# A change to a kernel

A Trainium2 kernel in Tile. Each change is traced through the code before it is run; then its result is given, and at the end why.

## The inputs

From the reference program:

~~~python
D_MODEL = 2048
BATCH = 1
SEQ = 256
DEPTH = 1
ATT_HEADS = 16
ATT_KV_HEADS = 2
HEAD_DIM = 64
ATT_WIDTH = ATT_HEADS * HEAD_DIM
KV_WIDTH = ATT_KV_HEADS * HEAD_DIM
GROUP = ATT_HEADS // ATT_KV_HEADS
WINDOW = 128
BLOCK = 128
ROT_DIM = HEAD_DIM // 4
ROPE_THETA = 500000.0
HG_HEADS = 8
HG_EXPAND = 128
HG_HEAD_V = 128
HG_F_WIDTH = HG_HEADS * HG_EXPAND
HG_V_WIDTH = HG_HEADS * HG_HEAD_V
CHUNK = 64
N_LB = DEPTH + 1
FFN_HIDDEN = ((8 * D_MODEL // 3 + 255) // 256) * 256
N_MOD = 6
IN_COLS = ATT_WIDTH + 2 * KV_WIDTH + 2 * HG_F_WIDTH + 2 * HG_V_WIDTH + 2 * D_MODEL
EPS = 1e-6
DEPTH_2 = 2
N_MIXERS = 2
GRID_W = 64
N_META = 16
NORM_EPS = 1e-6
ATTN_HEADS = 16
ATTN_KV_HEADS = 8
ATTN_GROUP = ATTN_HEADS // ATTN_KV_HEADS
ATTN_HEAD_DIM = 128
ATTN_WIDTH = ATTN_HEADS * ATTN_HEAD_DIM
ATTN_KV_WIDTH = ATTN_KV_HEADS * ATTN_HEAD_DIM
ATTN_IN = 2 * ATTN_WIDTH + 2 * ATTN_KV_WIDTH
Q_BLOCK = 128
ROPE_THETA_2 = 10000.0
ROPE_AXIS_DIM = ATTN_HEAD_DIM // 2
GLA_HEADS = 4
def setup_inputs(seed=0):
    out = dict(first_inputs(seed))
    for name, value in second_inputs(seed + 1).items():
        if name != "x":
            out[name + "_2"] = value
    return out
def setup_inputs(seed=0):
    import zlib
    import numpy as np
    out = dict(_drawn_inputs(seed))
    spreads = {}
    factors = {'hg_lower_bounds': 2.785,
     'attn_q_norm_2': 8.0,
     'attn_k_norm_2': 8.0,
     'gla_o_norm_2': 26.086,
     'post_norm_2': 2.746}
    for name, (base, spread) in spreads.items():
        noise = np.random.default_rng([zlib.crc32(name.encode()), seed]).standard_normal(out[name].shape)
        drawn = base * np.exp(spread * noise) if base else spread * noise
        out[name] = __import__('jax').numpy.asarray(drawn.astype(out[name].dtype))
    for name, factor in factors.items():
        out[name] = (out[name] * factor).astype(out[name].dtype)
    return out
~~~

## The kernel

This version passes the check below. Parts that the changes do not touch are left out, as marked.

~~~python
from contextlib import ExitStack
import concourse.bass as bass
import concourse.tile as tile
from concourse import mybir
from concourse._compat import with_exitstack
F32 = mybir.dt.float32
F32R = mybir.dt.float32r
I32 = mybir.dt.int32
U8 = mybir.dt.uint8
AF = mybir.ActivationFunctionType
ALU = mybir.AluOpType
AX = mybir.AxisListType
PSUM = bass.MemoryType.PSUM
D = 2048
S = 256
META = 16
T2 = S + META
KT = D // 128
HID = 5632
FGROUPS = [16, 16, 12]
CW = 1024
KG = [2, 2, 4, 4, 4]
G1 = 28
GF = 6
G2 = 6
TF = S + 2
LAG2 = 2
NSLOT = 22
NT1 = 13
NT2 = 4
NRAW = 5
NHOLD = 5
NSPLIT = 3
_VCOLS = {}
# ... lines 35 to 40 left out
NVEC = _n
_FCOLS = {}
# ... lines 43 to 47 left out
NFC = _n
NUC = 8 * 128 + 64
def _tile_chunks(ap, nk):
    kc = nk if nk <= 8 else nk // 2
    return [ap[:, k0 * 128:(k0 + kc) * 128] for k0 in range(0, nk, kc)]
# ... lines 53 to 76 left out
def body(ctx, tc, a, out, dbg=None):
    nc = tc.nc
    ctx.enter_context(tc.manual_schedule())
    cst = ctx.enter_context(tc.tile_pool(name="cst", bufs=1))
    wraw = ctx.enter_context(tc.tile_pool(name="wraw", bufs=NRAW))
    whp = ctx.enter_context(tc.tile_pool(name="whp", bufs=NSPLIT))
    wlp = ctx.enter_context(tc.tile_pool(name="wlp", bufs=NSPLIT))
    sm = ctx.enter_context(tc.tile_pool(name="sm", bufs=4))
    slp = ctx.enter_context(tc.tile_pool(name="slp", bufs=NSLOT))
    t1p = ctx.enter_context(tc.tile_pool(name="t1p", bufs=NT1))
    t2p = ctx.enter_context(tc.tile_pool(name="t2p", bufs=NT2))
    ps = ctx.enter_context(tc.tile_pool(name="ps", bufs=8, space=PSUM))
    def bank(name):
        return ps.tile([128, 512], F32, tag="b", name=name)
    def slot(name, dt=F32):
        return slp.tile([128, 4 * T2], dt, tag="s", name=name)
    def slot4(name, dt=F32):
        return slot(name, dt)[:, :4 * S].rearrange("p (a t) -> p a t", a=4)
    def tiles(name, n, T, dt=F32):
        sl = {}
        class Lazy:
            def __getitem__(self, i):
                if i // 4 not in sl:
                    sl[i // 4] = slot(f"{name}{i // 4}", dt)
                return sl[i // 4][:, (i % 4) * T:(i % 4 + 1) * T]
            def two(self, i):
                return sl[i // 4][:, (i % 4) * T:(i % 4 + 2) * T].rearrange(
                    "p (a t) -> p a t", a=2)
        return Lazy()
    def t1(name="t1", T=S):
        return t1p.tile([128, T2], F32, tag="t", name=name)[:, :T]
    def t2(name="t2", n=2, T=S):
        return t2p.tile([128, 2 * T2], F32, tag="t", name=name)[:, :n * T].rearrange(
            "p (a t) -> p a t", a=n)
    def small(name, n):
        return sm.tile([128, n], F32, tag=name, name=name)
    tt = nc.vector.tensor_tensor
    stt = nc.vector.scalar_tensor_tensor
    ts = nc.vector.tensor_scalar
    act = nc.scalar.activation
    def dump(name, ap):
        if dbg and name in dbg:
            nc.sync.dma_start(out=dbg[name], in_=ap)
    vec = cst.tile([128, NVEC], F32, name="vec")
    fc = cst.tile([128, NFC], F32, name="fc")
    uc = cst.tile([128, NUC], U8, name="uc")
    nc.scalar.dma_start(out=vec, in_=a["vec"])
    nc.scalar.dma_start(out=fc, in_=a["fc"])
    def load_x():
        xs = [slot("x") for _ in range(KT // 4)]
        for i, t in enumerate(xs):
            nc.sync.dma_start(out=t, in_=a["xt"][i])
        return [xs[k // 4][:, (k % 4) * T2:(k % 4 + 1) * T2] for k in range(KT)]
    x = load_x()
    def V(name, i=0, n=1):
        o, w = _VCOLS[name]
        return vec[:, o + i:o + i + n]
    def C(name, i=0, n=None):
        o, w = _FCOLS[name]
        n = w - i if n is None else n
        return fc[:, o + i:o + i + n]
    ident = C("ident")
    ones = C("ones")
    identr = cst.tile([128, 128], F32R, name="identr")
    maskr = cst.tile([128, 2 * 128], F32R, name="maskr")
    hh = [cst.tile([128, T2], F32R, name=f"hh{k}") for k in range(KT)]
    hl = [cst.tile([128, T2], F32R, name=f"hl{k}") for k in range(KT)]
    mod = cst.tile([128, 6 * KT], F32, name="mod")
    ada2 = cst.tile([128, 1], F32, name="ada2")
    gcol = cst.tile([128, 4, KT], F32, name="gcol")
    r2 = cst.tile([128, T2], F32, name="r2")
    plan = _plan(a)
    raws, splits = {}, {}
    ptr = dict(dma=0, hi=0, lo=0, use=0)
    def dma_chunks(upto):
        while ptr["dma"] < min(upto, len(plan)):
            i = ptr["dma"]
            n = plan[i].shape[1]
            raws[i] = wraw.tile([128, CW], F32, tag="raw", name="raw")
            nc.sync.dma_start(out=raws[i][:, :n], in_=plan[i])
            ptr["dma"] += 1
    def split_hi(upto):
        while ptr["hi"] < min(upto, len(plan)):
            i = ptr["hi"]
            n = plan[i].shape[1]
            dma_chunks(i + 1)
            wh = whp.tile([128, CW], F32R, tag="wh", name="wh")
            nc.scalar.copy(wh[:, :n], raws[i][:, :n])
            splits[i] = [wh, None]
            ptr["hi"] += 1
    def split_lo(upto):
        while ptr["lo"] < min(upto, len(plan)):
            i = ptr["lo"]
            n = plan[i].shape[1]
            split_hi(i + 1)
            wl = wlp.tile([128, CW], F32R, tag="wl", name="wl")
            tt(out=wl[:, :n], in0=raws.pop(i)[:, :n], in1=splits[i][0][:, :n].bitcast(F32),
               op=ALU.subtract)
            splits[i][1] = wl
            ptr["lo"] += 1
    def next_chunk():
        i = ptr["use"]
        ptr["use"] += 1
        split_lo(i + 1)
        split_hi(i + NSPLIT)
        return splits.pop(i)
    def later_chunks():
        i = ptr["use"]
        split_lo(i + NSPLIT - 1)
        split_hi(i + NSPLIT)
        dma_chunks(i + NSPLIT + 1)
    def mm3(o, wh, wl, xh, xl, first, last, skip=False):
        kw = dict(skip_group_check=True) if skip else {}
        nc.tensor.matmul(o, lhsT=wh, rhs=xh, start=first, stop=False, **kw)
        nc.tensor.matmul(o, lhsT=wh, rhs=xl, start=False, stop=False, **kw)
        nc.tensor.matmul(o, lhsT=wl, rhs=xh, start=False, stop=last, **kw)
    bg = []
    st_ = dict(credit=0.0, quota=0.0, rate=0.0)
    def spawn(gen, name=None):
        bg.append((name, gen))
    def advance(item):
        try:
            return next(item[1])
        except StopIteration:
            bg.remove(item)
            return 0.0
    def bg_step(budget, width=14):
        st_["credit"] = min(st_["credit"] + budget, 2.5)
        for item in list(bg)[:width]:
            if st_["credit"] <= 0:
                break
            st_["credit"] -= advance(item)
        st_["quota"] = min(st_["quota"] + st_["rate"], 4.0)
        if st_["quota"] >= 1.0:
            st_["quota"] -= 1.0
            st_["credit"] -= later_step()
    done = set()
    def until(*keys):
        while any(k not in done for k in keys):
            yield 0.0
    held = dict(n=0, most=NHOLD)
    def acquire(n):
        while held["n"] + n > held["most"]:
            yield 0.0
        held["n"] += n
    def release(n):
        held["n"] -= n
    def finish(*names):
        while any(n in names for n, _ in bg):
            bg_step(2.0, 8)
    def run(nk, hi, lo, T, evac, n):
        acc = bank("acc")
        kc = nk if nk <= 8 else nk // 2
        for k0 in range(0, nk, kc):
            wh, wl = next_chunk()
            for kk in range(kc):
                ks = slice(kk * 128, (kk + 1) * 128)
                k = k0 + kk
                mm3(acc[:, :T], wh[:, ks], wl[:, ks], hi(k), lo(k), k == 0, k == nk - 1)
            later_chunks()
            budget = kc * T * 3 / 2400.0 - kc * 128 / 960.0 - 0.07
            if k0 + kc == nk:
                budget -= evac(n, acc[:, :T]) or 0.0
            bg_step(budget)
    def rsqrt(v, r, t):
        ts(out=t.bitcast(I32), in0=v.bitcast(I32), scalar1=1, scalar2=None,
           op0=ALU.arith_shift_right)
        ts(out=r.bitcast(I32), in0=t.bitcast(I32), scalar1=-1, scalar2=0x5F3759DF,
           op0=ALU.mult, op1=ALU.add)
        for _ in range(3):
            stt(out=t, in0=r, scalar=-0.5, in1=v, op0=ALU.mult, op1=ALU.mult)
            tt(out=t, in0=t, in1=r, op=ALU.mult)
            stt(out=r, in0=t, scalar=1.5, in1=r, op0=ALU.add, op1=ALU.mult)
    def blocks(T):
        return [(o, min(128, T - o)) for o in range(0, T, 128)]
    def mean_eps(v, src, T, w, width):
        nf = T // 128 * w
        ts(out=v[:, :nf], in0=src[:, :nf], scalar1=1.0 / width, scalar2=1e-6, op0=ALU.mult,
           op1=ALU.add)
        m = T % 128
        if m:
            ts(out=v[:m, nf:nf + w], in0=src[:m, nf:nf + w], scalar1=1.0 / width, scalar2=1e-6,
               op0=ALU.mult, op1=ALU.add)
    def rstd_rows(acc, T, width):
        bl = blocks(T)
        n = len(bl)
        st = bank("st")
        v, r, w = small("rv", 4), small("rr", 4), small("rw", 4)
        for i, (o, m) in enumerate(bl):
            nc.tensor.matmul(st[:m, i:i + 1], lhsT=acc[:, o:o + m], rhs=ones[:, 0:1], start=True,
                             stop=True)
        if T % 128:
            nc.vector.memset(v, 1.0)
        mean_eps(v, st, T, 1, width)
        rsqrt(v[:, :n], r[:, :n], w[:, :n])
        dg = t2("dg", 3, 128)
        for i, (o, m) in enumerate(bl):
            ts(out=dg[:m, i, :m], in0=ident[:m, :m], scalar1=r[:m, i:i + 1], scalar2=None,
               op0=ALU.mult)
        yield 1.3
        rb = bank("rb")
        for i, (o, m) in enumerate(bl):
            nc.tensor.matmul(rb[:, o:o + m], lhsT=ones[:m, :], rhs=dg[:m, i, :m], start=True,
                             stop=True)
        return rb
    def now(gen):
        while True:
            try:
                next(gen)
            except StopIteration as e:
                return e.value
    def rstd_heads(ss, nh, T, back=True):
        bl = blocks(T)
        c = t1("rc", T)[:nh]
        nc.scalar.copy(c, ss[:nh, :T])
        yield 0.0
        qt = bank("qt")
        v, r, w = small("hv", 24), small("hr", 24), small("hw", 24)
        n = len(bl) * nh
        if T % 128:
            nc.vector.memset(v[:, :n], 1.0)
        for i, (o, m) in enumerate(bl):
            nc.tensor.transpose(qt[:m, i * nh:(i + 1) * nh], c[:, o:o + m], ident[:nh, :nh])
        mean_eps(v, qt, T, nh, 128)
        rsqrt(v[:, :n], r[:, :n], w[:, :n])
        yield 1.0
        if not back:
            return r
        bk = bank("rbk")
        for i, (o, m) in enumerate(bl):
            nc.tensor.transpose(bk[:nh, o:o + m], r[:m, i * nh:(i + 1) * nh], ident[:m, :m])
        c = t1("rc", T)[:nh]
        nc.scalar.copy(c, bk[:nh, :T])
        yield 0.0
        return c
    def pair(hi, lo, t, scale=None):
        if scale is None:
            nc.scalar.copy(hi, t)
        else:
            nc.scalar.mul(hi, t, scale)
        yield 0.0
        pair_lo(hi, lo, t, scale)
        yield 0.34
    def pair_lo(hi, lo, t, scale=None):
        if scale is None:
            tt(out=lo, in0=t, in1=hi.bitcast(F32), op=ALU.subtract)
        else:
            stt(out=lo, in0=t, scalar=scale, in1=hi.bitcast(F32), op0=ALU.mult, op1=ALU.subtract)
    ada_raw = []
    ada_todo = []
    def modv(s, j, n=1):
        return mod[:, s * KT + j:s * KT + j + n]
    def unit_first(j0, g):
        def view(t):
            return t[:, :2 * KT].rearrange("p (s j) -> p s j", s=2)[:, :, j0:j0 + g].rearrange(
                "p s (b q) -> p s b q", b=2)
        return dict(w=g * 64, view=view, j0=j0, g=g)
    def ada_take():
        return wraw.tile([128, CW], F32, tag="raw", name="araw")
    def ada_load(take=ada_take):
        if ada_todo:
            u, k = ada_todo.pop(0)
            raw = take()
            cs = slice(u["j0"] * 128, (u["j0"] + u["g"]) * 128)
            nc.sync.dma_start(out=raw[:, :4 * u["w"]].rearrange("p (s d) -> p s d", s=2),
                              in_=a["w_ada"][k][:, :, cs])
            ada_raw.append((u, k, raw))
    def ada_use():
        u, k, raw = ada_raw.pop(0)
        w = u["w"]
        if k == 0:
            u["bank"] = bank("ada")
        for i in range(4):
            nc.tensor.matmul(u["bank"][32 * i:32 * i + 32, :w],
                             lhsT=V("c", k).to_broadcast([128, 32]),
                             rhs=raw[:, i * w:(i + 1) * w], start=(k == 0), stop=(k == KT - 1),
                             skip_group_check=True)
        return u if k == KT - 1 else None
# ... lines 355 to 371 left out
    def later_load():
        if later_todo:
            s, j, half = later_todo.pop(0)
            raw = wraw.tile([128, CW], F32, tag="raw", name="araw")
            nc.sync.dma_start(out=raw, in_=a["w_adat"][(s - 2) * KT + j, :,
                                                       half * CW:(half + 1) * CW])
            later_raw.append((s, j, half, raw))
    def later_use():
        s, j, half, raw = later_raw.pop(0)
# ... lines 381 to 387 left out
        g = {2: (1, "gqm", 0.0), 4: (2, "gpf", 1.0), 5: (3, "gqf", 0.0)}.get(s)
        if g is not None:
            stt(out=gcol[:, g[0], j:j + 1], in0=m, scalar=g[2], in1=V(g[1], j), op0=ALU.add,
                op1=ALU.mult)
    def later_sets(*sets):
        if not cb:
            cb.extend(slot("cb")[:, :CW] for _ in range(2))
            for i in range(2):
                nc.sync.dma_start(
                    out=cb[i], in_=a["c"][i * CW:(i + 1) * CW].partition_broadcast(128))
        later_todo.extend((s, j, h) for s in sets for j in range(KT) for h in range(2))
    def later_step():
        cost = 0.0
        if later_raw:
            later_use()
            cost = 1.3
        later_load()
        return cost
    def later_finish():
        while later_todo or later_raw:
            later_step()
    def shift_columns():
        for j in range(KT):
            nc.scalar.copy(hh[j][:, S:TF], modv(3, j).to_broadcast([128, 2]))
        yield 0.0
        for j in range(KT):
            tt(out=hl[j][:, S:TF], in0=modv(3, j).to_broadcast([128, 2]),
               in1=hh[j][:, S:TF].bitcast(F32), op=ALU.subtract)
            if j % 4 == 3:
                yield 0.3
    R = slice(META, T2)
    P = [slot4(f"P{g}") for g in range(2)]
# ... lines 420 to 423 left out
    def to_tokens(t, dst, key=None):
        vt = bank("vt")
        for b in range(2):
            nc.tensor.transpose(vt[:, b * 128:(b + 1) * 128], t[:, b * 128:(b + 1) * 128], ident)
        nc.scalar.copy(dst, vt[:, :256].rearrange("p (b d) -> p b d", b=2))
        done.add(key)
        yield 0.0
    def first_place(n):
        if n >= 24:
            n -= 24
            return pair_of(qr, n), aq_pair(n)
        kind, g = ((0, 0), (0, 1), (1, 0), (2, 0), (1, 1), (2, 1))[n // 4]
        i = n % 4
        t = (P, qh, ih)[kind][g][:, i:i + 2]
        return t, (f_pair, q_pair, i_pair)[kind](g, i, t)
    def pair_of(tl, n):
        tl[n]
        return tl.two(n)
    def f_pair(g, i, t):
        yield 0.0
        act(out=t, in_=t, func=AF.Sigmoid)
        done.add(("f", g, i))
        yield 0.0
    def q_pair(g, i, t):
        yield 0.0
        th = t2("th")
        act(out=th, in_=t, func=AF.Tanh, scale=0.5)
        yield 0.0
        stt(out=t, in0=th, scalar=1.0, in1=t, op0=ALU.add, op1=ALU.mult)
        done.add(("q", g, i))
        yield 0.6
    def i_pair(g, i, t):
        yield 0.0
        if i == 0:
            vtok[g] = slot(f"vtok{g}")[:, :1024].rearrange("p (h b d) -> p h b d", h=4, b=2)
        yield from to_tokens(t[:, 0], vtok[g][:, i], None)
        yield from to_tokens(t[:, 1], vtok[g][:, i + 1], ("i", g, i))
    def aq_pair(n):
        yield 0.0
        yield from rope1(n, qr[n], qr[n])
        yield from rope1(n + 1, qr[n + 1], qr[n + 1])
    hgn2 = cst.tile([128, 1], F32, name="hgn2")
    gon2 = cst.tile([128, 4], F32, name="gon2")
    hpi = cst.tile([128, 1], F32, name="hpi")
    lbt = cst.tile([128, 5, 8], F32, name="lbt")
# ... lines 469 to 492 left out
    def angles():
# ... lines 494 to 509 left out
        act(out=cos1, in_=trn, func=AF.Sin, scale=-1.0, bias=hpi)
        done.add("angles")
        yield 0.0
    H1 = (lambda k: hh[k][:, :S]), (lambda k: hl[k][:, :S])
    def win(evac, n):
        run(KT, H1[0], H1[1], S, evac, n)
    ohh, ohl = tiles("ohh", 8, S, F32R), tiles("ohl", 8, S, F32R)
    oah, oal = tiles("oah", 8, S, F32R), tiles("oal", 8, S, F32R)
    def hgrn(g):
# ... lines 519 to 528 left out
        S0 = slot("S0")[:, :1024].rearrange("p (h b t) -> p h b t", h=4, b=2)
        nc.gpsimd.memset(S0, 0.0)
        yield 0.8
        act(out=key, in_=Pg, func=AF.Copy, scale=-1.0, bias=1.0)
        act(out=Pg, in_=Pg, func=AF.Ln)
        dump(f"logf{g}", Pg)
        yield 0.0
        def scores(lhs, rhs):
            out_ = []
            for pr in range(2):
                sb = bank("hgs")
                for i in range(4):
                    hd, b = pr * 2 + i // 2, i % 2
                    sl = slice(b * 128, (b + 1) * 128)
                    nc.tensor.matmul(sb[:, i * 128:(i + 1) * 128], lhsT=lhs[:, hd, sl],
                                     rhs=rhs[:, hd, sl], start=True, stop=True)
                out_.append(sb)
            return out_
        def put(lev, banks):
            m = uc[:, lev * 128:(lev + 1) * 128].unsqueeze(1).to_broadcast([128, 4, 128])
            for pr, sb in enumerate(banks):
                nc.vector.copy_predicated(
                    S0[:, pr * 2:pr * 2 + 2].rearrange("p h b t -> p (h b) t"), m,
                    sb.rearrange("p (a t) -> p a t", a=4))
        pend = None
        for lev in range(8):
            h = 1 << lev
            n = 4 * S // (2 * h)
            spl = lambda t: t.rearrange("p a (n two h) -> p (a n) two h", two=2, h=h)
            Pv, qv, kv = spl(Pg), spl(q), spl(key)
            last = Pv[:, :, 0, h - 1:h].to_broadcast([128, n, h])
            if lev:
                pend = (lev - 1, scores(Rt, Rt))
            else:
                pend = (7, scores(key, q))
            Rt = slot4("R")
            Rv = spl(Rt)
            act(out=Rv[:, :, 1, :], in_=Pv[:, :, 1, :], func=AF.Exp)
            if lev:
                tt(out=Rv[:, :, 0, :], in0=last, in1=Pv[:, :, 0, :], op=ALU.subtract)
            yield 0.6
            if lev:
                act(out=Rv[:, :, 0, :], in_=Rv[:, :, 0, :], func=AF.Exp)
            else:
                nc.scalar.copy(Rv[:, :, 0, :], kv[:, :, 0, :])
            put(*pend)
            yield 1.2
            tt(out=Rv[:, :, 1, :], in0=Rv[:, :, 1, :], in1=qv[:, :, 1, :], op=ALU.mult)
            if lev:
                tt(out=Rv[:, :, 0, :], in0=Rv[:, :, 0, :], in1=kv[:, :, 0, :], op=ALU.mult)
            if lev < 7:
                tt(out=Pv[:, :, 1, :], in0=Pv[:, :, 1, :], in1=last, op=ALU.add)
            yield 1.8
        release(2)
        sb = bank("hgx")
        for i in range(4):
            nc.tensor.matmul(sb[:, i * 128:(i + 1) * 128], lhsT=Rt[:, i, 0:128],
                             rhs=Rt[:, i, 128:256], start=True, stop=True)
        SX = key.rearrange("p a t -> p (a t)")[:, :512].rearrange("p (h t) -> p h t", h=4)
        nc.scalar.copy(SX, sb.rearrange("p (h t) -> p h t", h=4))
        yield 0.0
        o_ = Pg
        for pr in range(2):
            ob = bank("oh")
            for i in range(2):
                hd = pr * 2 + i
                o = ob[:, i * S:(i + 1) * S]
                vt = vtok[g][:, hd]
                nc.tensor.matmul(o[:, 0:128], lhsT=vt[:, 0], rhs=S0[:, hd, 0], start=True,
                                 stop=True)
                nc.tensor.matmul(o[:, 128:256], lhsT=vt[:, 0], rhs=SX[:, hd], start=True,
                                 stop=False)
                nc.tensor.matmul(o[:, 128:256], lhsT=vt[:, 1], rhs=S0[:, hd, 1], start=False,
                                 stop=True)
            nc.scalar.mul(o_[:, pr * 2:pr * 2 + 2], ob.rearrange("p (h t) -> p h t", h=2), 0.5)
        sq = slot4("R")
        act(out=sq, in_=o_, func=AF.Square)
        dump(f"oh{g}", o_)
        yield 0.0
        ss = bank("hgq")
        for i in range(4):
            nc.tensor.matmul(ss[:4, :S], lhsT=C("esel", 7 - i, 4), rhs=sq[:, i], start=(i == 0),
                             stop=(i == 3))
        hr = yield from rstd_heads(ss, 4, S)
        for i in range(4):
            rb = bank("hrb")
            nc.tensor.matmul(rb[:, :S], lhsT=ident[:4, i:i + 1].to_broadcast([4, 128]), rhs=hr,
                             start=True, stop=True)
            tt(out=o_[:, i], in0=rb[:, :S], in1=o_[:, i], op=ALU.mult)
            yield 0.34
        ohs[g] = o_
        done.add(("hgrn", g))
    ohs = {}
    def hg_gate(hd, t):
        while hd // 4 not in ohs:
            yield 0.0
        stt(out=t, in0=t, scalar=1.0, in1=ohs[hd // 4][:, hd % 4], op0=ALU.add, op1=ALU.mult)
        yield 0.34
        yield from pair(ohh[hd], ohl[hd], t, hgn2)
    def rope1(n, t, dst):
        yield from until("angles")
        pq = bank("pq")
        nc.tensor.matmul(pq[:, :S], lhsT=C("perm1"), rhs=t, start=True, stop=True)
        u = t1()
        tt(out=u, in0=pq[:, :S], in1=sin1, op=ALU.mult)
        tt(out=t, in0=t, in1=cos1, op=ALU.mult)
        tt(out=dst, in0=t, in1=u, op=ALU.add)
        done.add(("rope", n))
        yield 1.0
    def evac_rope1(n, p):
        t = t1()
        nc.scalar.copy(t, p)
        spawn(rope1(n, t, qr[n] if n < 8 else kr), "rope")
    def evac_av(n, p):
        t = t1()
        nc.scalar.copy(t, p)
        spawn(to_tokens(t, vat.rearrange("p (b d) -> p b d", b=2), "vat"), "rope")
    att = dict(live=0)
    def two(name, tb):
        if tb:
            return t2(name, 2, 256)
        return t1(name).rearrange("p (a t) -> p a t", a=2)
    def attend1(g, jq):
        yield from until("vat", ("rope", 8), ("rope", 2 * jq), ("rope", 2 * jq + 1))
        while att["live"] >= 2:
            yield 0.0
        att["live"] += 1
        yield from acquire(2)
        p0 = slice(64 * g, 64 * g + 64)
        sk = V("sink", g * 8 + jq * 2, 2)
        scs = []
        for tb in range(2):
            w = 128 * (tb + 1)
            sc = bank("asc")
            m = maskr[:, 256 - w:].unsqueeze(1).to_broadcast([128, 2, w])
            nc.tensor.matmul(sc[:, :2 * w].rearrange("p (i w) -> p i w", i=2), lhsT=identr, rhs=m,
                             start=True, stop=False)
            for i in range(2):
                nc.tensor.matmul(sc[:, i * w:(i + 1) * w],
                                 lhsT=qr[jq * 2 + i][p0, tb * 128:(tb + 1) * 128],
                                 rhs=kr[p0, 0:w], start=False, stop=(i == 1))
            scs.append(sc[:, :2 * w].rearrange("p (i w) -> p i w", i=2))
        mx = small("mx", 24).rearrange("p (b i c) -> p b i c", b=2, i=2)
        for tb in range(2):
            nc.vector.tensor_reduce(out=mx[:, tb, :, 0], in_=scs[tb], axis=AX.X, op=ALU.max)
        for tb in range(2):
            stt(out=mx[:, tb, :, 1], in0=mx[:, tb, :, 0], scalar=0.125, in1=sk, op0=ALU.mult,
                op1=ALU.max)
        for tb in range(2):
            tt(out=mx[:, tb, :, 3], in0=sk, in1=mx[:, tb, :, 1], op=ALU.subtract)
        ts(out=mx[:, :, :, 2], in0=mx[:, :, :, 1], scalar1=-1.0, scalar2=None, op0=ALU.mult)
        yield 1.5
        act(out=mx[:, :, :, 3], in_=mx[:, :, :, 3], func=AF.Exp)
        pr = []
        for tb in range(2):
            sv = two("s", tb)
            for i in range(2):
                act(out=sv[:, i], in_=scs[tb][:, i], func=AF.Exp, scale=0.125,
                    bias=mx[:, tb, i, 2:3], accum_out=mx[:, tb, i, 4:5])
            pr.append(sv)
        release(2)
        yield 0.0
        tt(out=mx[:, :, :, 4], in0=mx[:, :, :, 4], in1=mx[:, :, :, 3], op=ALU.add)
        nc.vector.reciprocal(out=mx[:, :, :, 5], in_=mx[:, :, :, 4])
        yield 0.3
        for tb in range(2):
            for i in range(2):
                nc.scalar.mul(pr[tb][:, i], pr[tb][:, i], mx[:, tb, i, 5:6])
        yield 0.0
        pT = []
        for tb in range(2):
            w = 128 * (tb + 1)
            tp = bank("atp")
            for i in range(2):
                for b in range(tb + 1):
                    c0 = i * w + b * 128
                    nc.tensor.transpose(tp[:, c0:c0 + 128], pr[tb][:, i, b * 128:(b + 1) * 128],
                                        ident)
            pt = two("pt", tb)
            nc.scalar.copy(pt, tp[:, :2 * w].rearrange("p (i w) -> p i w", i=2))
            pT.append(pt)
        yield 0.0
        ob = bank("ao")
        for i in range(2):
            nc.tensor.matmul(ob[p0, i * S:i * S + 128], lhsT=vat[:, p0], rhs=pT[0][:, i],
                             start=True, stop=True)
            for b in range(2):
                nc.tensor.matmul(ob[p0, i * S + 128:i * S + 256],
                                 lhsT=vat[:, b * 128 + p0.start:b * 128 + p0.stop],
                                 rhs=pT[1][:, i, b * 128:(b + 1) * 128], start=(b == 0),
                                 stop=(b == 1))
        for i in range(2):
            nc.scalar.copy(oah[jq * 2 + i][p0], ob[p0, i * S:(i + 1) * S])
        yield 0.0
        for i in range(2):
            pair_lo(oah[jq * 2 + i][p0], oal[jq * 2 + i][p0], ob[p0, i * S:(i + 1) * S])
        att["live"] -= 1
        yield 0.7
    def evac_gh(n, p):
        t = t1("gh")
        act(out=t, in_=p, func=AF.Tanh, scale=0.5)
        spawn(hg_gate(n, t), "hg")
    st = bank("st")
    for k in range(KT):
        sq = t1()
        act(out=sq, in_=x[k][:, R], func=AF.Square)
        nc.tensor.matmul(st[:, :S], lhsT=ones, rhs=sq, start=(k == 0), stop=(k == KT - 1))
    rbs, v, w = t1("rbs"), t1("rv"), t1("rw")
    ts(out=v, in0=st[:, :S], scalar1=1.0 / D, scalar2=1e-6, op0=ALU.mult, op1=ALU.add)
    rsqrt(v, rbs, w)
    units = [unit_first(sum(KG[:i]), g) for i, g in enumerate(KG)]
    ada_todo += [(u, k) for u in units for k in range(KT)]
    take = lambda: slot("araw")[:, :CW]
    def first_h(k):
        hf = hfs[k] = t1("hf")
        stt(out=hf, in0=x[k][:, R], scalar=gcol[:, 0, k:k + 1], in1=rbs, op0=ALU.mult,
            op1=ALU.mult)
        act(out=hh[k][:, :S], in_=hf, func=AF.Identity, bias=modv(0, k))
    def first_lo(k):
        stt(out=hl[k][:, :S], in0=hfs.pop(k), scalar=modv(0, k), in1=hh[k][:, :S].bitcast(F32),
            op0=ALU.add, op1=ALU.subtract)
    hfs = {}
    for _ in range(6):
        ada_load(take)
    for k in range(KT):
        u = ada_use()
        if k < KT - 6:
            ada_load(take)
        else:
            dma_chunks(min(k - KT + 7, 4))
    now(ada_columns(u))
    for _ in range(4):
        ada_load(take)
    for k in range(KG[0]):
        first_h(k)
    for k in range(KG[0]):
        first_lo(k)
    k0 = 0
    for gi, g in enumerate(KG):
        m = 8 // g
        nch = G1 // m
        steps, fin = 0, None
        last = gi == len(KG) - 1
        for c in range(nch):
            wh, wl = next_chunk()
            banks = []
            for i in range(m):
                if i % 2 == 0:
                    banks.append(bank("acc"))
                o = banks[-1][:, i % 2 * S:(i % 2 + 1) * S]
                for kk in range(g):
                    ks = slice((i * g + kk) * 128, (i * g + kk + 1) * 128)
                    mm3(o, wh[:, ks], wl[:, ks], hh[k0 + kk][:, :S], hl[k0 + kk][:, :S],
                        kk == 0 and i % 2 == 0, kk == g - 1, skip=True)
            if c == nch - 2 and not last:
                next(fin)
                for k in range(k0 + g, k0 + g + KG[gi + 1]):
                    first_h(k)
            if c == nch - 1 and not last:
                for k in range(k0 + g, k0 + g + KG[gi + 1]):
                    first_lo(k)
            later_chunks()
            for i, p in enumerate(banks):
                dst, then = first_place(c * m + i * 2)
                p = p.rearrange("p (a t) -> p a t", a=2)
                if gi == 0:
                    nc.scalar.copy(dst, p)
                else:
                    tt(out=dst, in0=p, in1=dst, op=ALU.add)
                if last:
                    spawn(then, "first")
            while not last and steps < min(KT, -(-KT * (c + 1) // (nch - 2))):
                u = ada_use()
                ada_load(take)
                steps += 1
                if u:
                    fin = ada_columns(u)
                    next(fin)
            if last:
                bg_step(0.8)
                if c == 8:
                    spawn(hgrn(0), "hg")
            if gi == 2:
                if c == 0:
                    later_constants()
                if c == 1:
                    spawn(angles(), "ang")
                bg_step(0.8)
        k0 += g
    later_sets(2, 4, 3)
    st_["rate"] = 0.65
    spawn(hgrn(1), "hg")
    for n in range(G1 - 24, 9):
        win(evac_rope1, n)
    win(evac_av, 0)
    for g in range(2):
        for jq in range(4):
            spawn(attend1(g, jq), "att")
    gat = tiles("gat", 2 * KT, S)
    def evac_gate(n, p):
        act(out=gat[n], in_=p, func=AF.Tanh, scale=0.5)
    def proj(n):
        y2 = []
        for oph, opl in ((oah, oal), (ohh, ohl)):
            wh, wl = next_chunk()
            yb = bank("yp")
            for k in range(8):
                ks = slice(k * 128, (k + 1) * 128)
                mm3(yb[:, :S], wh[:, ks], wl[:, ks], oph[k], opl[k], k == 0, k == 7)
            y2.append(yb[:, :S])
            later_chunks()
            if len(y2) == 1:
                ta = t1()
                stt(out=ta, in0=gat[2 * n], scalar=1.0, in1=y2[0], op0=ALU.add, op1=ALU.mult)
                bg_step(1.0)
            else:
                tb = t1()
                stt(out=tb, in0=gat[2 * n + 1], scalar=1.0, in1=y2[1], op0=ALU.add, op1=ALU.mult)
                tt(out=ta, in0=ta, in1=tb, op=ALU.add)
                spawn(pair(H1[0](n), H1[1](n), ta, 0.5), "pair")
                bg_step(0.7)
    for n in range(28):
        win(evac_gate, n)
    for n in range(8):
        while n // 4 not in ohs:
            bg_step(2.0)
        win(evac_gh, n)
    for n in range(28, 32):
        win(evac_gate, n)
    finish("hg", "att", "rope")
    x[:] = load_x()
    for n in range(KT):
        proj(n)
    dump("oah", oah[3].bitcast(F32))
    dump("ohh", ohh[3].bitcast(F32))
    dump("mgh", hh[3][:, :S].bitcast(F32))
    def add_sq(acc, sq, n):
        if n == 0:
            nc.vector.tensor_copy(acc, sq)
        else:
            tt(out=acc, in0=acc, in1=sq, op=ALU.add)
        yield 0.34
    def evac_y(y, acc, T):
        def evac(n, p):
            nc.scalar.copy(y[n], p)
            sq = t1("sq", T)
            act(out=sq, in_=p, func=AF.Square)
            spawn(add_sq(acc, sq, n), "y")
        return evac
    def residual(rb, y, T, col, k):
        t0 = T2 - T
        t = t1("u", T)
        tt(out=t, in0=rb[:, :T], in1=y[k], op=ALU.mult)
        stt(out=x[k][:, t0:], in0=t, scalar=col, in1=x[k][:, t0:], op0=ALU.mult, op1=ALU.add)
    def next_layer(y, yacc, Ty, ycol, Tx, xcol, G, T, evac):
        rb = now(rstd_rows(yacc, Ty, D))
        st = bank("xst")
        accs = [bank("wave") for _ in range(G)]
        t0 = T2 - Tx
        def begin(k):
            if k >= KT:
                return
            residual(rb, y, Ty, ycol(k), k)
            nc.scalar.mul(hh[k][:, :Tx], x[k][:, t0:], xcol(k))
            sqs[k] = t1("sq", Tx)
            act(out=sqs[k], in_=x[k][:, t0:], func=AF.Square)
        def begin_lo(k):
            if k < KT:
                pair_lo(hh[k][:, :Tx], hl[k][:, :Tx], x[k][:, t0:], xcol(k))
        sqs = {}
        begin(0)
        begin(1)
        begin_lo(0)
        for k in range(KT):
            wh, wl = next_chunk()
            for g in range(G):
                ks = slice(g * 128, (g + 1) * 128)
                mm3(accs[g][:, :T], wh[:, ks], wl[:, ks], hh[k][:, :T], hl[k][:, :T], k == 0,
                    k == KT - 1)
            nc.tensor.matmul(st[:, :Tx], lhsT=ones, rhs=sqs.pop(k), start=(k == 0),
                             stop=(k == KT - 1))
            begin_lo(k + 1)
            later_chunks()
            begin(k + 2)
        v, w = t1("xv", Tx), t1("xw", Tx)
        ts(out=v, in0=st[:, :Tx], scalar1=1.0 / D, scalar2=1e-6, op0=ALU.mult, op1=ALU.add)
        rsqrt(v, r2[:, :Tx], w)
        for g in range(G):
            evac(g, accs[g][:, :T])
    finish("pair")
    y, yacc = tiles("y", KT, S), t1("yacc")
    for n in range(KT):
        run(KT, H1[0], H1[1], S, evac_y(y, yacc, S), n)
    later_finish()
    spawn(shift_columns(), "y")
    finish("y")
    ffc = cst.tile([128, 88], F32, name="ffc")
    ffs = {}
    zz = {}
    def evac_ff(n, p):
        j, up = n // 2, n % 2
        cc = ffc[:, n:n + 1]
        nc.vector.tensor_copy(cc, p[:, S:S + 1])
        t = t1("t")
        tt(out=t, in0=p[:, :S], in1=r2[:, :S], op=ALU.mult)
        spawn(ff_up(j, t, cc, zz["h"], zz["l"]) if up else ff_gate(j, t, cc), "ff")
        return 0.45
    def ff_gate(j, t, cc):
        m = t1("m")
        act(out=m, in_=t, func=AF.Sigmoid, bias=cc)
        yield 0.0
        stt(out=m, in0=t, scalar=cc, in1=m, op0=ALU.add, op1=ALU.mult)
        ffs[j] = m
        yield 0.34
    def ff_up(j, t, cc, zh, zl):
        while j not in ffs:
            yield 0.0
        stt(out=t, in0=t, scalar=cc, in1=ffs.pop(j), op0=ALU.add, op1=ALU.mult)
        yield 0.34
        yield from pair(zh[j], zl[j], t)
    H2 = (lambda k: hh[k][:, :TF]), (lambda k: hl[k][:, :TF])
    y2, yacc2 = tiles("y", KT, S), t1("yacc")
    def evac_part(gi):
        def evac(n, p):
            if gi == 0:
                nc.scalar.copy(y2[n], p)
            else:
                tt(out=y2[n], in0=p, in1=y2[n], op=ALU.add)
            if gi == len(FGROUPS) - 1:
                spawn(y2_sq(n), "y")
            return 0.34 * min(gi, 1)
        return evac
    def y2_sq(n):
        sq = t1("sq")
        act(out=sq, in_=y2[n], func=AF.Square)
        yield 0.0
        yield from add_sq(yacc2, sq, n)
    for gi, gn in enumerate(FGROUPS):
        zz["h"], zz["l"] = tiles("zh", gn, S, F32R), tiles("zl", gn, S, F32R)
        n0 = 0
        if gi == 0:
            next_layer(y, yacc, S, lambda k: gcol[:, 1, k:k + 1], S,
                       lambda k: gcol[:, 2, k:k + 1], GF, TF, evac_ff)
            dump("x1", x[5])
            later_sets(5)
            st_["rate"] = 0.2
            n0 = GF
        for n in range(n0, 2 * gn):
            run(KT, H2[0], H2[1], TF, evac_ff, n)
        finish("ff")
        zh, zl = zz["h"], zz["l"]
        for n in range(KT):
            run(gn, lambda k: zh[k], lambda k: zl[k], S, evac_part(gi), n)
    later_finish()
    finish("y")
    T = T2
    tbs = blocks(T)
    HA = (lambda k: hh[k]), (lambda k: hl[k])
# ... lines 987 to 991 left out
    def scaled(name, p, r=slice(0, T2)):
        t = t1(name, p.shape[1])
        tt(out=t, in0=p, in1=r2[:, r], op=ALU.mult)
        return t
    def rope2(t, dst):
        pq = bank("pq2")
        nc.tensor.matmul(pq[:, :T], lhsT=C("perm2"), rhs=t, start=True, stop=True)
        u = t1("ru", T)
        tt(out=u, in0=pq[:, :T], in1=C("sin2"), op=ALU.mult)
        tt(out=t, in0=t, in1=C("cos2"), op=ALU.mult)
        tt(out=dst, in0=t, in1=u, op=ALU.add)
# ... lines 1003 to 1024 left out
    def evac_k2(n, p):
        t = scaled("rt", p)
        spawn(key_head(n, t), "kv")
        return 0.35
    def value_head(n, t):
        vt = bank("vt")
        for b, (o, m) in enumerate(tbs):
            nc.tensor.transpose(vt[:m, b * 128:(b + 1) * 128], t[:, o:o + m], ident)
        for b, (o, m) in enumerate(tbs):
            nc.scalar.copy(vt2[b][:m, n, :], vt[:m, b * 128:(b + 1) * 128])
        yield 0.0
    def evac_v2(n, p):
        spawn(value_head(n, scaled("rt", p)), "kv")
        return 0.35
# ... lines 1039 to 1095 left out
    def evac_q2(n, p):
        spawn(query_head(n, scaled("rt", p)), "at")
        return 0.35
    oph, opl = tiles("oph", 16, T, F32R), tiles("opl", 16, T, F32R)
    def evac_g2(n, p):
        spawn(gate_head(n, scaled("g", p)), "gate")
        return 0.35
    def gate_head(n, g):
        t = t1("gt", T)
        act(out=t, in_=g, func=AF.Tanh, scale=0.5)
        yield 0.0
        stt(out=t, in0=t, scalar=1.0, in1=g, op0=ALU.add, op1=ALU.mult)
        yield 0.35
        while n not in oo:
            yield 0.0
        tt(out=t, in0=t, in1=oo.pop(n), op=ALU.mult)
        yield 0.35
        yield from pair(oph[n], opl[n], t, 0.5)
# ... lines 1114 to 1119 left out
    def evac_seq(i, p):
        f, n = seq[i]
        return f(n, p)
    next_layer(y2, yacc2, S, lambda k: gcol[:, 3, k:k + 1], T, lambda k: V("pre", k), G2, T,
               evac_seq)
    dump("x2", x[5])
    for i in range(G2, len(seq)):
        if i == 16:
            finish("kv")
# ... lines 1129 to 1132 left out
    for n in range(KT):
        run(KT, lambda k: oph[k], lambda k: opl[k], T, evac_y(y, yacc, T), n)
    finish("y")
    HR = (lambda k: hh[k][:, R]), (lambda k: hl[k][:, R])
# ... lines 1137 to 1140 left out
    gph, gpl = tiles("gph", 16, S, F32R), tiles("gpl", 16, S, F32R)
    fl = lambda t: t.rearrange("p a t -> p (a t)")
    Ns, qks, SSs, vbs, gouts = {}, {}, {}, {}, {}
    def gla_gates(hd):
        if hd:
            yield from until(("gates", hd - 1))
        N = slot("N").rearrange("p (a t) -> p a t", a=4)
        E = slot("E").rearrange("p (a t) -> p a t", a=4)
# ... lines 1149 to 1165 left out
        Ns[hd] = N
        done.add(("gates", hd))
        yield 1.2
    def gla_scores(hd):
        while hd not in Ns:
            yield 0.0
        N = Ns.pop(hd)
# ... lines 1173 to 1219 left out
        for h in (64, 128):
            nb = S // (2 * h)
            halves = lambda t: t.rearrange("p a (n two h) -> p a n two h", two=2, h=h)
            v, gv, qv, kv = (halves(t) for t in (N[:, :, R], graw, q, kx[:, :, R]))
            tl = tot[:, :, 0:nb]
# ... lines 1225 to 1227 left out
            LU = slot("LU")[:, :1024].rearrange("p (a t) -> p a t", a=8)
            L, U = LU[:, 0:4], LU[:, 4:8]
# ... lines 1230 to 1269 left out
        SS = slot("SS")[:, :3 * S].rearrange("p (a t) -> p a t", a=3)
# ... lines 1271 to 1300 left out
    def gla_out(hd):
        while hd not in SSs:
            yield 0.0
        SS, (vv, vM) = SSs.pop(hd), vbs.pop(hd)
# ... lines 1305 to 1323 left out
    def evac_lr(_, p):
        tt(out=lr, in0=p, in1=r2, op=ALU.mult)
        for hd in range(4):
            spawn(gla_gates(hd), "gates")
        return 0.35
# ... lines 1329 to 1343 left out
    def evac_gv(i, p):
        hd, n = divmod(i, 4)
        spawn(gla_value(hd, n, scaled("vt", p)), f"go{hd}")
        if n == 3:
            spawn(gla_out(hd), f"go{hd}")
        return 0.35
    def evac_go(n, p):
        spawn(gla_gate(n, scaled("g", p, R)), "gate")
        return 0.35
    def gla_gate(n, g):
        t = t1("gt")
        act(out=t, in_=g, func=AF.Tanh, scale=0.5)
        yield 0.0
        stt(out=t, in0=t, scalar=1.0, in1=g, op0=ALU.add, op1=ALU.mult)
        yield 0.34
        while n // 4 not in gouts:
            yield 0.0
        tt(out=t, in0=t, in1=gouts[n // 4][:, n % 4], op=ALU.mult)
        yield 0.34
        yield from pair(gph[n], gpl[n], t, gon2[:, n % 4:n % 4 + 1])
    seq3 = [(evac_lr, 0, False)]
    for hd in range(5):
# ... lines 1366 to 1368 left out
        if hd >= 1:
            seq3 += [(evac_go, (hd - 1) * 4 + n, True) for n in range(4)]
    next_layer(y, yacc, T, lambda k: V("post", k), T, lambda k: V("pre", KT + k), G2, T,
               lambda i, p: seq3[i][0](seq3[i][1], p))
    dump("x3", x[5])
    for i in range(G2, len(seq3)):
        f, n, real = seq3[i]
        h = HR if real else HA
# ... lines 1377 to 1379 left out
    for n in range(KT):
        run(KT, lambda k: gph[k], lambda k: gpl[k], S, evac_y(y, yacc, S), n)
    finish("y")
    rb = now(rstd_rows(yacc, S, D))
# ... lines 1384 to 1386 left out
def _pack(np, w, cols):
    K = w.shape[0]
    kt = K // 128
    v = w.reshape(kt, 128, w.shape[1])
    out = np.zeros((len(cols), 128, kt, 128), w.dtype)
    for i, c in enumerate(cols):
        for dst, src, n in c:
            out[i, :, :, dst:dst + n] = v[:, :, src:src + n].transpose(1, 0, 2)
    return out.reshape(len(cols), 128, kt * 128)
def _wave(np, w, cols):
    kt, g = w.shape[0] // 128, len(cols)
    return _pack(np, w, cols).reshape(g, 128, kt, 128).transpose(2, 1, 0, 3).reshape(
        kt, 128, g * 128)
def _full(start, n):
    return [[(0, start + i * 128, 128)] for i in range(n)]
def _layout(inp):
# ... lines 1403 to 1457 left out
    a["gk_up"] = f["gla_gk_up_2"][0]
    col = lambda t: np.asarray(t).reshape(-1, 128).T
    parts = dict(c=col(f["c"][0]), bada=col(f["b_ada"][0]), gpm=col(f["g_pre_mix"][0]),
                 gqm=col(f["g_post_mix"][0]), gpf=col(f["g_pre_ffn"][0]),
                 gqf=col(f["g_post_ffn"][0]), hglb=col(f["hg_lower_bounds"]),
# ... lines 1463 to 1492 left out
    sidx, tidx = p[:, None], p[None, :]
    fcs = dict(ident=np.eye(128, dtype=f32), ones=np.ones((128, 128), f32), perm1=perm1,
               perm2=perm2, cos2=np.cos(angs.astype(np.float64)).astype(f32),
               sin2=np.sin(angs.astype(np.float64)).astype(f32),
# ... lines 1497 to 1503 left out
        same = (sidx // (2 * h)) == (tidx // (2 * h))
# ... lines 1505 to 1509 left out
def kernel(**inputs):
# ... lines 1511 to 1516 left out
    aps = {n: nc.dram_tensor(f"in_{n}", v.shape, _mybir.dt.from_np(v.dtype),
                             kind="ExternalInput").ap() for n, v in arrays.items()}
    out = nc.dram_tensor("out_t", (D, S), F32, kind="ExternalOutput").ap()
# ... lines 1520 to 1524 left out
~~~

## The check

Each version is built for the chip and then run in the instruction-level simulator with its race detector on. The run must end, and the outputs must be finite and agree with the reference within bounds. A version can fail by a data race, a semaphore race, a deadlock, NaN or inf, wrong values, a read of memory that it has not written, or a refusal by the build. The simulator fills memory that was never written with NaN and refuses most reads of bytes that still belong to an earlier tile. Tile gives a tile its slot at its first write; tiles of one tag take their slots in the order in which the code first writes them, while other ready work may be reordered; a deadlock over slots is found when the kernel is built.

## Change 1, to the kernel above

~~~diff
--- before.py
+++ after.py
@@ -207,7 +207,7 @@
                 break
             st_["credit"] -= advance(item)
         st_["quota"] = min(st_["quota"] + st_["rate"], 4.0)
-        if st_["quota"] >= 1.0:
+        if st_["quota"] >= 1.0 and st_["credit"] > 0.0:
             st_["quota"] -= 1.0
             st_["credit"] -= later_step()
     done = set()
@@ -221,6 +221,9 @@
         held["n"] += n
     def release(n):
         held["n"] -= n
+    def settle(cond):
+        while not cond():
+            bg_step(2.0)
     def finish(*names):
         while any(n in names for n, _ in bg):
             bg_step(2.0, 8)
@@ -643,7 +646,7 @@
         t = t1()
         nc.scalar.copy(t, p)
         spawn(to_tokens(t, vat.rearrange("p (b d) -> p b d", b=2), "vat"), "rope")
-    att = dict(live=0)
+    att = dict(live=0, done=0)
     def two(name, tb):
         if tb:
             return t2(name, 2, 256)
@@ -723,6 +726,7 @@
         for i in range(2):
             pair_lo(oah[jq * 2 + i][p0], oal[jq * 2 + i][p0], ob[p0, i * S:(i + 1) * S])
         att["live"] -= 1
+        att["done"] += 1
         yield 0.7
     def evac_gh(n, p):
         t = t1("gh")
@@ -816,7 +820,7 @@
                 bg_step(0.8)
         k0 += g
     later_sets(2, 4, 3)
-    st_["rate"] = 0.65
+    st_["rate"] = 0.25
     spawn(hgrn(1), "hg")
     for n in range(G1 - 24, 9):
         win(evac_rope1, n)
@@ -848,17 +852,21 @@
                 spawn(pair(H1[0](n), H1[1](n), ta, 0.5), "pair")
                 bg_step(0.7)
     for n in range(28):
+        if n == 12:
+            settle(lambda: 0 in ohs)
+        if n == 20:
+            settle(lambda: att["done"] == 8)
         win(evac_gate, n)
     for n in range(8):
-        while n // 4 not in ohs:
-            bg_step(2.0)
+        settle(lambda: len(ohs) == 2)
         win(evac_gh, n)
     for n in range(28, 32):
         win(evac_gate, n)
     finish("hg", "att", "rope")
-    x[:] = load_x()
+    st_["rate"] = 0.85
     for n in range(KT):
         proj(n)
+    x[:] = load_x()
     dump("oah", oah[3].bitcast(F32))
     dump("ohh", ohh[3].bitcast(F32))
     dump("mgh", hh[3][:, :S].bitcast(F32))
~~~

### Trace

1. Hunks in order.
 - `bg_step`: `later_step()` is gated on positive credit. It touches the tag `raw` (5 slots), the two `cb` tiles and the `mod` columns.
 - `settle(cond)`: a trace-time loop of `bg_step(2.0)`.
 - `att` gains `done`, incremented after the last `pair_lo` of an attend item.
 - The rate goes from 0.65 to 0.25. This moves where later steps fall.
 - Gate loop: settle on `0 in ohs` at n = 12 and on eight attends at n = 20. This touches the order of tag `s` (22 slots), `t` (13 and 4) and PSUM (8 banks).
 - The `evac_gh` loop settles on both groups. The rate becomes 0.85 before `proj`, and `load_x()` moves behind it.

2. Can the credit gate lose a modulation column? `later_sets(2, 4, 3)` queues 3*16*2 = 96 items. The consumers are `shift_columns` (set 3) and `gcol[:, 1]`, `gcol[:, 2]` in `next_layer`. Before both stands `later_finish()`, whose loop `while later_todo or later_raw: later_step()` does not pass through the gate. Set 5 is likewise drained by the second `later_finish()`, before `gcol[:, 3]`. The rate changes only how many steps are left for that call. The body of `later_use` is partly left out, but its calls are the same and in the same order.

3. Does the changed interleaving overfill `raw`? `later_step` uses the pending tile before it loads the next, so at most one later tile is outstanding. After `later_chunks` with use = i, low splits reach i+1 and DMAs reach i+3, so chunks i+2 and i+3 hold two slots. Sum: 3 of 5. A burst in `later_finish` keeps the same one-outstanding form. No cycle arises here.

4. Can a `settle` loop forever at build time? Each call adds 2.0 to the credit. An advance can overdraw it by less than 2, and a later step costs 1.3 only when credit is positive, so credit becomes positive again. The default width is 14. At n = 12 the list can hold two `hgrn`, eight `attend1` and leftover rope or first items. Leftovers stand ahead of the attends and wait only on `angles`, spawned in wave 2 and earlier in the list. They finish and leave, and ten items then fit in 14.

5. The `held` counter: `most` is 5, attends take 2, and `hgrn` calls `release(2)`; its acquire is in left-out lines. If both groups hold 4, an attend waits for the first release. `hgrn` does not wait on an attend in any printed line, and an attend releases after its softmax step without a further acquire. `att["live"]` is decremented in the same step as `done`. All eight attends therefore reach 8 exactly, and the comparison `== 8` is evaluated only between passes. `0 in ohs` and `len(ohs) == 2` follow from `ohs[g] = o_` at each group's end, and nothing pops `ohs`.

6. Slots of tag `s` at the gate loop, as far as printed. A group in its levels holds P, q, key, S0, R and vtok: 6, so two groups hold at most 12. `qr` takes 2, `cb` takes 2, and the small tiles (`kr`, `vat`, `cos1`, `sin1`; declarations left out) perhaps 2. That is 18. Gates 0..11 add `gat` tiles 0..2, giving 21. Gate 12 would open the fourth `gat` tile. By then `hgrn(0)` has ended and only `P[0]` of its six remains, so the sum is 13 + 3 = 16, or 17 with the fourth.

7. Could `oah` and `oal` (4 slots) open while both groups are in their levels? That would give 18 + 3 + 4 = 25. If the left-out lines acquire 2 per group, as `release(2)` suggests, then with both groups in their levels at once 4 + 2 > 5 would stop every attend until one group leaves its levels. It then takes about six passes to reach the first `nc.scalar.copy(oah[...])`. Meanwhile `hgrn(0)`, earlier in the list, emits its output matmuls, the last readers of S0, SX and vtok. The sum is then about 13 + 3 + 4 = 20.

8. At n = 20, before `gat` tile 5: P0 1, group one 6, `cb` 2, `qr` 2, small 2, attention pairs 4, `gat` 5, which gives 22 of 22 at worst. After the settle the readers of `qr`, `kr` and `vat` are all emitted, so those slots are released before the sixth tile needs one. The new settles lower the peak, since gate tiles otherwise open alongside the groups. At the `evac_gh` loop: P 2, `cb` 2, attention 4, `gat` 7, then `ohh`/`ohl` 4, making 19, and 20 with the last gate tile.

9. Small pools with denser background work. Two live attends take two t2 tiles each (`s`, `pt` at tb = 1), 4 of 4. `q_pair` also takes a t2, but `hgrn` needs its result and those items precede the attends. t1 sees 4 from attends plus at most about six rope sources and one `u`, under 13. `mx` has 4 buffers for 2 live attends. PSUM: attends hold two banks each only under `acquire`; `tp` is read within its own step, and `ob` is read once more by `pair_lo` in the next step.

10. `load_x` after `proj`: does anything read `x` between? `proj` reads `gat`, `oah`, `ohh` and the chunks, and writes `hh[n][:, :S]`. The pair items read `ta`. The first new reader is `residual` in `next_layer`, after the y runs. `x[:] =` replaces the elements in place, so the closures see the new views, and the DMA-to-read order is Tile's dependency. The old x tiles have their last reader in `first_h`.

11. Could the x DMAs block the sync queue in front of weight chunks? At that point `gat` 8, `oah`..`ohl` 8 and `cb` 2 make 18 at most, plus 4 is 22, and the readers of the first sixteen are already emitted. `y` then takes slots freed by `proj`. No x load waits for an instruction behind it.

12. `proj` at rate 0.85: can pairs starve until t1 fills? Each n adds 1.7 credit, a pair costs 0.34, and `bg_step` advances the list before the later step, which now needs positive credit. Backlog stays at a few `ta` tiles. `finish("pair")` closes the rest before the y runs read `hh` and `hl`. Overwriting `hh[n]` follows the last `win`, as Tile orders it.

13. Weighing: no access loses its producer, and no arithmetic changes. The riskiest part is tag `s` at n = 20, with about 22 of 22, where left-out declarations keep the sum from being exact. It is closed by `settle(lambda: att["done"] == 8)` standing ahead of the sixth gate tile. The riskiest new access is the late x, closed by `x[:] = load_x()` preceding every `residual`. The forecast is a pass, with a slot deadlock as the remaining risk.

Verdict before the run: it passes the check (chance of passing: 85 in 100).

### Result

The version passed the check.

## Why change 1 passed

A near version deadlocked:

~~~text
DeadlockException: Deadlock detected!
Tile t1_7911 (needed by I-7912, InstTensorScalarPtr from kernel.py::846) is waiting for a slot of tag 't' of pool 't1p' (bufs=13); all of that tag's slots are held by t1_6990, t1_7062, t1_7137, t1_7212, t1_7284, t1_7359, t1_7434, t1_7509, t1_7579, t1_7654, t1_7729, t1_7801, t1_7875.
Tile araw_7923 (needed by I-7924, InstDMACopy from kernel.py::376) is waiting for a slot of tag 'raw' of pool 'wraw' (bufs=5); all of that tag's slots are held by araw_7878, araw_7916, araw_7919, raw_7873, raw_7909.
If the tiles on a line above must be live at the same time, raise bufs= for their tag or give some of them another tag.
[cut]
~~~

From that version to this one:

~~~diff
--- before.py
+++ after.py
@@ -208,5 +208,5 @@
             st_["credit"] -= advance(item)
         st_["quota"] = min(st_["quota"] + st_["rate"], 4.0)
-        if st_["quota"] >= 1.0:
+        if st_["quota"] >= 1.0 and st_["credit"] > 0.0:
             st_["quota"] -= 1.0
             st_["credit"] -= later_step()
@@ -222,4 +222,7 @@
     def release(n):
         held["n"] -= n
+    def settle(cond):
+        while not cond():
+            bg_step(2.0)
     def finish(*names):
         while any(n in names for n, _ in bg):
@@ -644,5 +647,5 @@
         nc.scalar.copy(t, p)
         spawn(to_tokens(t, vat.rearrange("p (b d) -> p b d", b=2), "vat"), "rope")
-    att = dict(live=0)
+    att = dict(live=0, done=0)
     def two(name, tb):
         if tb:
@@ -724,4 +727,5 @@
             pair_lo(oah[jq * 2 + i][p0], oal[jq * 2 + i][p0], ob[p0, i * S:(i + 1) * S])
         att["live"] -= 1
+        att["done"] += 1
         yield 0.7
     def evac_gh(n, p):
@@ -817,5 +821,5 @@
         k0 += g
     later_sets(2, 4, 3)
-    st_["rate"] = 0.4
+    st_["rate"] = 0.25
     spawn(hgrn(1), "hg")
     for n in range(G1 - 24, 9):
@@ -849,8 +853,11 @@
                 bg_step(0.7)
     for n in range(28):
+        if n == 12:
+            settle(lambda: 0 in ohs)
+        if n == 20:
+            settle(lambda: att["done"] == 8)
         win(evac_gate, n)
     for n in range(8):
-        while n // 4 not in ohs:
-            bg_step(2.0)
+        settle(lambda: len(ohs) == 2)
         win(evac_gh, n)
     for n in range(28, 32):
@@ -858,7 +865,7 @@
     finish("hg", "att", "rope")
     st_["rate"] = 0.85
-    x[:] = load_x()
     for n in range(KT):
         proj(n)
+    x[:] = load_x()
     dump("oah", oah[3].bitcast(F32))
     dump("ohh", ohh[3].bitcast(F32))
~~~

The place most easily broken is `proj`. Each `ta = t1()` stays live until its spawned `pair` has run `pair_lo`, and `t1p` has 13 slots. One `n` credits 1.0 + 0.7 = 1.7. At rate 0.85, two `bg_step` calls make 1.7 later steps at 1.3 each, or 2.21. Ungated, as in the near version, those steps alone lose 0.51 per `n`. Credit sinks, the loop stops at `if st_["credit"] <= 0`, and pairs starve.

The message fits this. The holders of `t` are 13 tiles 70 to 75 ids apart, likely one `ta` per `n`. The wanted `t1_7911` comes 36 ids after the last, likely the `tb` of the same `n`. The readers that would free a `ta` come later in code order. The `raw` wait likely follows: the `later_use` work behind the stuck Vector instruction cannot free its `araw` tiles.

`and st_["credit"] > 0.0` prevents it. A later step now starts only from positive credit, so it leaves more than -1.3. The next two calls restore 1.7, and pairs advance again before a large backlog forms. The deciding rule, that a tile waits while all slots of its tag are held and that such a deadlock is found at build, comes from the check text and the message. The new settles and the later `load_x()` passed too, but this message names neither tag `s` nor an x tile.

On a chip. No chip run of this version is shown, and a pass in the simulator leaves that open.

The trace in hindsight. The forecast was right. Step 12 decided it: it asked whether pairs starve until t1 fills, and closed that with the later step that "now needs positive credit". It did not set 2.21 against 1.7, so it did not show that the ungated form fails, and step 13 ranked tag `s` as the riskiest part instead. Steps 5 to 8 rested on left-out lines, among them the acquire in `hgrn` and the declarations of `kr`, `vat`, `cos1` and `sin1`. The result settles that tag `s` and the settle loops build and end without deadlock. It does not confirm the 22 of 22 count.

To carry over. When background work draws on a shared credit and its rate changes, compare its cost per trip with the credit added per trip. If cost can exceed income, check that a gate keeps the consumers that free pool slots from starving.
